# A change to a kernel

A Trainium2 kernel in raw Bass. Each change is traced through the code before it is run; then its result is given, and at the end why.

## The inputs

From the reference program:

~~~python
D_MODEL = 2048
BATCH = 1
SEQ = 256
DEPTH = 1
SSM_WIDTH = D_MODEL // 2
SSM_GROUP = 16
SSM_GROUPS = SSM_WIDTH // SSM_GROUP
SSM_STATE = 64
ATTN_WIDTH = D_MODEL - SSM_WIDTH
HEAD_DIM = 128
N_HEADS = ATTN_WIDTH // HEAD_DIM
DILATED_BRANCHES = ((128, 1), (512, 4), (2048, 16))
FFN_HIDDEN = ((8 * D_MODEL + 3 * 256 - 1) // (3 * 256)) * 256
IN_PROJ_WIDTH = SSM_WIDTH + 3 * ATTN_WIDTH
N_MOD = 6
DT_MIN = 1e-3
DT_MAX = 1e-1
NORM_EPS = 1e-6
MASK_VALUE = -1e30
CHUNK = 64
N_META = 16
D_MIX = D_MODEL
D_POOL = D_MIX // 2
POOL_WINDOWS = (2, 4, 8, 16)
N_POOL_GROUPS = len(POOL_WINDOWS)
POOL_GROUP = D_POOL // N_POOL_GROUPS
D_ATT = D_MIX - D_POOL
N_HEADS_2 = D_ATT // HEAD_DIM
D_IN = D_POOL + 3 * D_ATT + N_HEADS_2
D_FF = ((8 * D_MODEL // 3 + 255) // 256) * 256
Q_BLOCK = 128
EPS = 1e-6
_drawn_inputs = setup_inputs
def setup_inputs(seed=0):
    out = dict(first_inputs(seed))
    for name, value in second_inputs(seed + 1).items():
        if name != "x":
            out[name + "_2"] = value
    return out
def setup_inputs(seed=0):
    import zlib
    import numpy as np
    out = dict(_drawn_inputs(seed))
    spreads = {}
    factors = {'norm1_w': 8.0,
     'ssm_a_re': 64.0,
     'ssm_a_im': 64.0,
     'ssm_log_dt': 64.0,
     'ssm_b_re': 64.0,
     'ssm_b_im': 64.0,
     'ssm_c_re': 64.0,
     'ssm_c_im': 64.0,
     'q_norm_w': 8.0,
     'k_norm_w': 8.0,
     'norm2_w': 8.0,
     'ffn1_norm_2': 11.368,
     'q_norm_2': 128.667,
     'k_norm_2': 101.287,
     'ffn2_norm_2': 10.932,
     'mix_norm_2': 4.001,
     'b_forget_2': 33.024,
     'pool_scale_2': 8.0}
    for name, (base, spread) in spreads.items():
        noise = np.random.default_rng([zlib.crc32(name.encode()), seed]).standard_normal(out[name].shape)
        drawn = base * np.exp(spread * noise) if base else spread * noise
        out[name] = __import__('jax').numpy.asarray(drawn.astype(out[name].dtype))
    for name, factor in factors.items():
        out[name] = (out[name] * factor).astype(out[name].dtype)
    return out
~~~

## The kernel

This version passes the check below. Parts that the changes do not touch are left out, as marked.

~~~python
from contextlib import ExitStack
import numpy as np
import concourse.bass as bass
from concourse import mybir
F32 = mybir.dt.float32
F32R = mybir.dt.float32r
ALU = mybir.AluOpType
ACT = mybir.ActivationFunctionType
AX_X = mybir.AxisListType.X
P = 128
D = 2048
KT = D // P
QUADS = KT // 4
SEQ = 256
META = 16
T = META + SEQ
HALFW = D // 2
HEADS = HALFW // P
FF = 5632
GROUP = 512
CK = 4
# ... lines 22 to 24 left out
SSM_TILES = 64 * STATES // P
STEP = 4
STEPS = SEQ // STEP
P_PHI, P_DEC, P_ZRE, P_ZIM, P_ARE, P_AIM, P_ROWS = 0, 1, 2, 3, 4, 8, 12
EPS = 1e-6
# ... lines 30 to 35 left out
SEQ_COLS = slice(META, T)
V_C, V_N1, V_N2, V_F1, V_MIX, V_F2, V_D, V_PS, V_QK = 0, 16, 32, 48, 64, 80, 96, 104, 112
V_ROWS = 116
SHIFT1, SCALE1, GATE1, SHIFT2, SCALE2, GATE2 = 0, 16, 32, 48, 64, 80
C_IDENT, C_ONES, C_ONEHOT, C_END = 0, 128, 256, 256 + HEADS * HEADS
# ... lines 41 to 45 left out
    sel = np.zeros((HEADS, HEADS, P), np.float32)
    for h in range(HEADS):
        sel[h, h] = 1.0
    dist, mult, mask = [], [], []
# ... lines 50 to 67 left out
        self.name, self.iters, self.groups, self.cpg, self.order = name, iters, groups, cpg, order
        self.body = len(order)
        self.per = {k: order.count(k) for k in "SV"}
        self.n0 = tally["n"]
        self.before = {k: tally[k] for k in "SV"}
# ... lines 73 to 86 left out
    def add(name, iters, groups, cpg, order=None):
# ... lines 88 to 105 left out
def build(nc, a, out):
    phases = plan()
    byname = {p.name: p for p in phases}
    order = {p.name: i for i, p in enumerate(phases)}
    stack = ExitStack()
    with stack:
# ... lines 112 to 115 left out
        def at(name, shape, dt=F32, offset=None):
            n = 4 * int(np.prod(shape[1:]))
            if offset is None:
                offset = cursor[0]
                cursor[0] += (n + 63) // 64 * 64
                assert cursor[0] <= base + slab_bytes, (name, cursor[0] - base, slab_bytes)
            return nc.alloc_sbuf_tensor_at(name, shape, dt, offset=offset)
# ... lines 123 to 126 left out
        res = at("res", [P, KT, T])
        act_at = cursor[0]
        act_hi = at("act_hi", [P, KT, T], F32R)
        act_lo = at("act_lo", [P, KT, T], F32R)
        hid_at = cursor[0]
        hid_hi = at("hid_hi", [P, KT, T], F32R)
        hid_lo = at("hid_lo", [P, KT, T], F32R)
        two_at = cursor[0]
        sig = at("sig", [P, 4, T])
        val = at("val", [P, 4, T])
        proj_at = cursor[0]
        proj = at("proj", [P, 32, T])
        ssq_at = cursor[0]
        ssq = at("ssq", [P, QUADS, T])
        rstd = at("rstd", [P, T])
# ... lines 142 to 144 left out
        mod = at("mod", [P, 96])
        bada = at("bada", [P, 96])
        gain = at("gain", [P, KT])
# ... lines 148 to 150 left out
        hs = at("hs", [P, 5, 32])
        ident = const[:, C_IDENT:C_IDENT + P]
        ones = const[:, C_ONES:C_ONES + P]
        def onehot(h):
            return const[:, C_ONEHOT + HEADS * h:C_ONEHOT + HEADS * (h + 1)]
        xin = at("xin", [P, 2, D], offset=hid_at)
        metain = at("metain", [META, D], offset=hid_at + 16384)
        vin = at("vin", [V_ROWS, P], offset=hid_at + 24576)
        badain = at("badain", [96, P], offset=hid_at + 24576 + 512)
# ... lines 160 to 166 stand in the diff
                "s": [two_at, two_at + 8704], "t": [act_at, act_at + 34816]}
        def over(which, name, shape, dt=F32):
            n = (4 * int(np.prod(shape[1:])) + 63) // 64 * 64
# ... lines 170 to 172 left out
            return at(name, shape, dt, offset=o)
# ... lines 174 to 206 left out
        sel = over("m", "sel", [HEADS, HEADS, P])
# ... lines 208 to 220 left out
        proj_r = at("proj_r", [P, 32, T], F32R, offset=proj_at)
# ... lines 222 to 226 left out
        mult = at("mult", [P, 384], offset=pw_at + 4 * 384 * HEADS)
# ... lines 228 to 234 left out
        ps = stack.enter_context(nc.psum_tensor("ps", [P, 8, 512], F32))
        def sem(name):
            return stack.enter_context(nc.semaphore(name))
        raw_landed = [sem(f"raw_landed{i}") for i in range(RING)]
        hi_ready, lo_ready = sem("hi_ready"), sem("lo_ready")
        chunk_done = sem("chunk_done")
        bank_free = [sem("bank_free_a"), sem("bank_free_b")]
        sig_ready, glu_mul, hid_step, hid_ready = sem("sig_ready"), sem("glu_mul"), sem("hid_step"), sem("hid_ready")
        gate_mul, next_hi_ready = sem("gate_mul"), sem("next_hi_ready")
        act_ready = sem("act_ready")
        sq_ready, ssq_ready, ssq_sum = sem("sq_ready"), sem("ssq_ready"), sem("ssq_sum")
        ms_ready, root_ready, norm_val, norm_bias = sem("ms_ready"), sem("root_ready"), sem("norm_val"), sem("norm_bias")
        dve_link, act_link, pool_link = sem("dve_link"), sem("act_link"), sem("pool_link")
        const_in, vec_in, x_in, mix_in = sem("const_in"), sem("vec_in"), sem("x_in"), sem("mix_in")
        x_t, vec_t, vec_copied, cond_ready, mod_ready = sem("x_t"), sem("vec_t"), sem("vec_copied"), sem("cond_ready"), sem("mod_ready")
        res_in, acc_step, mod_sum, mod_read = (sem(n) for n in ("res_in", "acc_step", "mod_sum", "mod_read"))
        par_t, c_turned, c_ready = (sem(n) for n in ("par_t", "c_turned", "c_ready"))
        e_mul, e_pow, e_slot, c_mul, c_pow, c_slot = (sem(n) for n in ("e_mul", "e_pow", "e_slot", "c_mul", "c_pow", "c_slot"))
# ... lines 253 to 268 stand in the diff
        sel_turned = sem("sel_turned")
        fg_mm, fg_step, cq_t, cq_ready = sem("fg_mm"), sem("fg_step"), sem("cq_t"), sem("cq_ready")
        pooled, pmm, pm_val, pm_hi, pm_free = sem("pooled"), sem("pmm"), sem("pm_val"), sem("pm_hi"), sem("pm_free")
        out_t, out_copied, out_done = sem("out_t"), sem("out_copied"), sem("out_done")
# ... lines 273 to 275 left out
        def w_ada(c, col):
            return ada_rows[:, CK * c:CK * c + CK, bass.ds(col, GROUP)]
        def source(name):
# ... lines 279 to 296 left out
            cpg = byname[name].cpg
            per = byname[name].groups
# ... lines 299 to 308 left out
        def stream(sp, name, head=True, rest=True):
# ... lines 310 to 358 left out
        def gather(pe, acc, bank_, col):
            for m in range(4):
                mm = pe.matmul(ps[:, bank_, col + m:col + m + 1], acc[:, P * m:P * m + P], ones[:, 0:1], start=True, stop=True,
                               skip_group_check=True)
            mm.then_inc(mod_sum, 1)
# ... lines 364 to 413 left out
        def group_done(eng, p, it, g):
            eng.wait_ge(chunk_done, p.before["S"] + it * p.per["S"] + (g + 1) * p.cpg)
        def group_index(p, it, g):
            return 1 + p.g0 // 2 + g // 2 + it * (p.groups // 2)
# ... lines 418 to 425 left out
        def products(pe, name, hi, lo, cols, ready, norm=None, beside=None, within=None):
            p = byname[name]
            n = cols.stop - cols.start
            shared = name == "w_in"
            def body(it, norm=None, within=None):
                for j in range(p.per["S"]):
# ... lines 432 to 435 left out
                    if norm and j == 3:
                        norm_pe(pe, norm, 4)
                    if norm and j == 4:
                        pe.wait_ge(ms_ready, NORMS.index(norm) + 1)
                    if beside:
                        beside(it * p.per["S"] + j)
                    if c == 0:
                        pe.wait_ge(bank_free[half], group_index(p, it, g))
# ... lines 444 to 457 stand in the diff
            for it in range(p.iters if beside else 0):
                body(it)
            loop(pe, 1 if norm or within else p.iters if beside else 0, p.iters, body)
        linked = {"dve": 0, "act": 0, "pool": 0}
        def link(eng, which, ins):
            s = {"dve": dve_link, "act": act_link, "pool": pool_link}[which]
            linked[which] += 1
            ins.then_inc(s, 1)
            eng.wait_ge(s, linked[which])
        NORMS = ["norm1", "norm2", "ffn1_2", "mix_2", "ffn2_2"]
        def norm_pe(pe, name, bank_=0):
            i = NORMS.index(name)
            for g in range(QUADS):
                pe.wait_ge(ssq_ready, QUADS * i + g + 1)
                mm = pe.matmul(ps[:, bank_, 0:T], ones, ssq[:, g, :], start=(g == 0), stop=(g == QUADS - 1))
            mm.then_inc(ssq_sum, 1)
        def root_act(act, name):
            act.wait_ge(ms_ready, NORMS.index(name) + 1)
            act.activation(rstd[:, :], rtmp[:, :], ACT.Sqrt).then_inc(root_ready, 1)
        def norm_act(act, name, shift=None):
# ... lines 478 to 492 stand in the diff
            dve.tensor_scalar(rtmp[:, :], ps[:, bank_, 0:T], 1.0 / D, EPS, ALU.mult, ALU.add).then_inc(ms_ready, 1)
        def root_dve(dve, name):
            i = NORMS.index(name)
# ... lines 496 to 525 stand in the diff
        total = 0
        for nm, k in (("norm1", 4), ("mix1", 2), ("norm2", 4), ("ffn1_2", 4), ("mix_2", 4), ("ffn2_2", 4)):
            ACT0[nm] = total
            total += k
        def squares_act(act, q, count, n):
            act.activation(sig[:, :, :], res[:, 4 * q:4 * q + 4, :] if isinstance(q, int) else
                           res[:, bass.ds(4 * q, 4), :], ACT.Square).then_inc(sq_ready, 1)
        def squares_dve(dve, q, count):
            dve.wait_ge(sq_ready, count + 1)
            o = ssq[:, q, :] if isinstance(q, int) else ssq[:, bass.ds(q, 1), :].rearrange("p a n -> p (a n)")
            dve.tensor_reduce(o, sig[:, :, :].rearrange("p t n -> p n t"), AX_X, ALU.add).then_inc(ssq_ready, 1)
        LATER = {"ffn1_2": V_F1, "mix_2": V_MIX, "ffn2_2": V_F2}
# ... lines 538 to 541 left out
        def next_hi(act, name, q):
            for t in range(4):
                k = 4 * q + t
                ins = act.activation(into(name)[0][:, k, :], res[:, k, :], ACT.Copy, scale=vecs[:, LATER[name] + k:LATER[name] + k + 1])
            ins.then_inc(next_hi_ready, 1)
        def next_lo(dve, name, q):
            dve.wait_ge(next_hi_ready, QUADS * list(LATER).index(name) + q + 1)
            for t in range(4):
                k = 4 * q + t
                ins = dve.scalar_tensor_tensor(out=into(name)[1][:, k, :], in0=res[:, k, :], scalar=vecs[:, LATER[name] + k:LATER[name] + k + 1],
                                               in1=into(name)[0][:, k, :].bitcast(F32), op0=ALU.mult, op1=ALU.subtract)
            ins.then_inc(act_ready, 1)
        def squares_next_act(count, name):
            def sq_act(act, p, it, g):
                squares_of(count)(act, p, it, g)
                next_hi(act, name, g + it * p.groups)
            return sq_act
# ... lines 559 to 567 left out
        def scaled_out(dve, p, it, g):
            group_done(dve, p, it, g)
            cols = slice(0, T)
            dst = proj[:, 4 * g:4 * g + 4, cols] if isinstance(it, int) and it == 0 else \
                proj[:, bass.ds(it * (4 * p.groups) + 4 * g, 4), cols]
            dve.tensor_tensor(dst, bank(g % 2, cols), per_token(cols), ALU.mult).then_inc(bank_free[g % 2], 1)
        def step_cols(t):
            return slice(META + STEPS * t, META + STEPS * t + STEPS)
        def copy_out(act, p, it, g):
# ... lines 577 to 579 left out
            if it == 0:
                for t in range(4):
                    for j in range(STEP):
                        ins = act.activation(proj[32 * j:32 * j + 32, 4 * g:4 * g + 4, step_cols(t)],
# ... lines 584 to 642 left out
        def add_dve(scale):
            def evac(dve, p, it, g):
                cols = ffn_cols(p.name) if p.name.startswith("ffn") else SEQ_COLS
                n = cols.stop - cols.start
                group_done(dve, p, it, g)
                for m in range(4):
                    k = 4 * g + m + it * (4 * p.groups)
                    r = tile_ap(res, k, cols)
                    s = scale[1] if scale[0] == "const" else (
                        mod[:, scale[1] + k:scale[1] + k + 1] if isinstance(k, int) else mod[:, bass.ds(scale[1] + k, 1)])
                    ins = dve.scalar_tensor_tensor(out=r, in0=ps[:, 4 * (g % 2) + m, 0:n], scalar=s, in1=r,
                                                   op0=ALU.mult, op1=ALU.add)
                ins.then_inc(bank_free[g % 2], 1)
            return evac
# ... lines 657 to 691 left out
        def ffn_act(act, f, pending, last, norm=None):
            for i in range(len(PARTS)):
                pending = run_phase(act, f"{f}.up{i}", split_hi, bind(act, gate_act), pending,
                                    ahead={5: lambda: root_act(act, norm)} if norm and i == 0 else None)
                e = last if i == len(PARTS) - 1 else nothing
                pending = run_phase(act, f"{f}.down{i}", split_hi, bind(act, e), pending)
            return pending
        def mean_root(dve, norm):
            return {4: lambda: mean_dve(dve, norm, 4), 5: lambda: root_dve(dve, norm)}
        def ffn_dve(dve, f, pending, evac, last, norm=None):
            for i in range(len(PARTS)):
                up = run_phase(dve, f"{f}.up{i}", split_lo, bind(dve, gate_dve), pending, accg2 if f == "ffn1" and i == 0 else None,
                               norm=i == 0 and not norm, ahead=mean_root(dve, norm) if norm and i == 0 else None)
                def settle(up=up, p=byname[f"{f}.down{i}"]):
                    up()
                    if p.g0:
                        for h in range(2):
                            dve.wait_ge(bank_free[h], p.g0 // 2)
                pending = run_phase(dve, f"{f}.down{i}", split_lo, bind(dve, last if i == len(PARTS) - 1 else evac), settle,
                                    ahead={3: lambda: gate2_dve(dve)} if f == "ffn1" and i == 0 else None)
            return pending
        SSM_IN = 16 * 8
        BLOCKS = SSM_TILES // 4
        BASE = 5
# ... lines 716 to 885 left out
        def e_slots(act, i):
            b = i % 2
            if i >= 2:
                act.wait_ge(k_ps, i - 1)
            for h in range(2):
                for r in range(2):
                    ins = act.activation(e_view(b, h, r)[:, :, 3, h, :], bb[half_rows(h), r, four(i), :], ACT.Copy)
            ins.then_inc(e_slot, 1)
        def c_slots(act, i):
            if i:
                act.wait_ge(y_mm, i)
            for h in range(2):
                for r in range(2):
                    ins = act.activation(c_view(h, r)[:, :, 0, h, :], ctr[half_rows(h), r, four(i), :], ACT.Copy)
# ... lines 900 to 915 left out
        def ssm_act(act, m):
# ... lines 917 to 920 left out
            i, slot = ssm_turn(m, 1)
            if slot == 0 and i < BLOCKS:
# ... lines 923 to 925 left out
                act.activation(bt[:, :, :, :].rearrange("p r t n -> p r (t n)"), ps[:, 5:7, :], ACT.Copy).then_inc(bt_ready, 1)
            if slot == 1:
                if i < BLOCKS:
                    tables(act, i)
                if i:
                    act.wait_ge(k_ps, i)
                    if i >= 2:
                        act.wait_ge(y_mm, i - 1)
                    k_ = ps[0:32, 5, :].rearrange("p (t q) -> p t q", t=4)
# ... lines 935 to 948 stand in the diff
            return x.rearrange("p (o t) n -> p o (t n)", o=1).broadcast_to([P, 2, SEQ])
        def states_in(dve, i):
# ... lines 951 to 953 left out
            if i:
                dve.wait_ge(h_ready, i)
            bu = ps[:, 4, :].rearrange("p (r n) -> p r n", r=2)
            dve.tensor_tensor(flat(t1), bu, both(cs), ALU.mult)
            dve.tensor_tensor(flat(t2), bu[:, ::-1, :], both(sn), ALU.mult).then_inc(rot_step, 1)
            dve.wait_ge(rot_step, 4 * i + 1)
            dve.tensor_tensor(t1[:, 0, :, :], t1[:, 0, :, :], t2[:, 0, :, :], ALU.add)
            dve.tensor_tensor(t1[:, 1, :, :], t1[:, 1, :, :], t2[:, 1, :, :], ALU.subtract).then_inc(rot_step, 1)
            dve.wait_ge(rot_step, 4 * i + 2)
            for r in range(2):
                ins = dve.tensor_tensor_scan(flat(gg)[:, r, :], dec[:, :, :].rearrange("p t n -> p (t n)"), flat(t1)[:, r, :],
# ... lines 965 to 975 left out
        def c_powers(dve, i):
# ... lines 977 to 988 left out
            if i:
                dve.wait_ge(y_mm, i)
            for h in range(2):
                dve.tensor_tensor(c_view(h, 0)[:, :, 1:5, h, :], m0[half_rows(h)], m1[half_rows(h)], ALU.add)
                ins = dve.tensor_tensor(c_view(h, 1)[:, :, 1:5, h, :], m2[half_rows(h)], m3[half_rows(h)], ALU.subtract)
            ins.then_inc(c_pow, 1)
        def ssm_dve(dve, m):
            i, slot = ssm_turn(m, 1)
            if slot == 0 and i:
                states_out(dve, i - 1)
            if slot == 1 and i < BLOCKS:
# ... lines 1000 to 1011 stand in the diff
                    pe.wait_ge(t_ready, i - 1)
                for r in range(2):
# ... lines 1014 to 1016 left out
            if slot == 1:
                if i < BLOCKS:
                    pe.wait_ge(bt_ready, i + 1)
                    pe.wait_ge(bank_free[i // 4], group_index(byname["w_in"], 0, i // 4) + 1)
                    if i:
                        pe.wait_ge(rot_step, 4 * (i - 1) + 1)
# ... lines 1023 to 1027 left out
                if i:
# ... lines 1029 to 1031 left out
                    for t in range(4):
                        for r in range(2):
                            pe.matmul(ps[0:32, 5, P * t:P * t + P], eb[:, b, r, t, 96:P], cp[:, r, t, 0:P], start=(r == 0), stop=False)
# ... lines 1035 to 1048 stand in the diff
                    for t in range(4):
                        o = STEPS * t
                        pe.matmul(ps[:, 7, o:o + STEPS], tt[:, t, :], proj[:, i - 1, step_cols(t)], start=True, stop=False)
# ... lines 1052 to 1096 stand in the diff
            def _(sp):
                sp.dma_start(vin[V_C:V_C + 16, :], a["c"].rearrange("a (t p) -> (a t) p", p=P)).then_inc(vec_in, 16)
                for row, nm in ((V_N1, "norm1_w"), (V_N2, "norm2_w"), (V_F1, "ffn1_norm_2"), (V_MIX, "mix_norm_2"), (V_F2, "ffn2_norm_2")):
                    sp.dma_start(vin[row:row + 16, :], a[nm].rearrange("a (t p) -> (a t) p", p=P)).then_inc(vec_in, 16)
                sp.dma_start(vin[V_D:V_D + 8, :], a["ssm_d"][0].rearrange("(t g) c -> t (g c)", t=8)).then_inc(vec_in, 16)
                sp.dma_start(vin[V_PS:V_PS + 8, :], a["pool_scale_2"].rearrange("a (t p) -> (a t) p", p=P)).then_inc(vec_in, 16)
                for i, nm in enumerate(("q_norm_w", "k_norm_w", "q_norm_2", "k_norm_2")):
                    sp.dma_start(vin[V_QK + i:V_QK + i + 1, :], a[nm]).then_inc(vec_in, 16)
                sp.dma_start(badain[:, :], a["b_ada"].rearrange("a (t p) -> (a t) p", p=P)).then_inc(vec_in, 16)
                stream(sp, "ada1")
                stream(sp, "w_in")
                stream(sp, "glu", rest=False)
                sp.wait_ge(x_in, 32)
            @block.scalar
            def _(act):
# ... lines 1112 to 1139 left out
                for q in range(QUADS):
                    v = (sig, val)[q % 2]
                    if q >= 2:
                        act.wait_ge(ssq_ready, q - 1)
                    act.activation(v[:, :, :], res[:, 4 * q:4 * q + 4, :], ACT.Square).then_inc(sq_ready, 1)
                params_act(act)
                act.wait_ge(mix_in, SSM_IN)
                act.activation(cd[:, :, :, :], c_nat[:, :, :, :].rearrange("p r i (o n) -> p (r i) o n", o=1).broadcast_to([P, 16, 2, STATES]),
                               ACT.Copy).then_inc(pre_act, 1)
                act.wait_ge(c_turned, 1)
                for r in range(2):
                    for h in range(2):
                        src = ps[half_rows(h), 2 * r:2 * r + 2, :].rearrange("p b (i q) -> p (b i) q", q=32)[:, :, 16 * h:16 * h + 16]
                        ins = act.activation(ctr[half_rows(h), r, :, :], src, ACT.Copy, scale=(1.0, -1.0)[r])
                ins.then_inc(c_ready, 1)
# ... lines 1155 to 1161 stand in the diff
            def _(pool):
                ssm_pool(pool)
            @block.vector
            def _(dve):
                dve.wait_ge(cond_ready, 1)
                def ada_body(it):
                    for j in range(4):
                        condition(dve, byname["ada1"], it, j, acc_of(acc1, it), j)
# ... lines 1170 to 1185 left out
                dve.tensor_tensor(mod[:, 0:32], ps[:, 5, 0:32], bada[:, 0:32], ALU.add).then_inc(bank_free[1], 1)
                dve.wait_ge(bank_free[1], 1)
                dve.tensor_scalar(gain[:, :], mod[:, 16:32], 1.0, None, ALU.add).then_inc(bank_free[0], 1)
                dve.wait_ge(bank_free[0], 1)
                link(dve, "dve", dve.tensor_tensor(gain[:, :], gain[:, :], vecs[:, V_N1:V_N1 + 16], ALU.mult))
# ... lines 1191 to 1196 stand in the diff
            def _(pe):
                pe.wait_ge(const_in, 16)
                pe.wait_ge(vec_in, 16 * 13)
# ... lines 1200 to 1202 left out
                for q in range(QUADS):
# ... lines 1204 to 1312 left out
        def units_act(act, beside=nothing):
# ... lines 1314 to 1333 left out
        def units_dve(dve, beside=nothing):
            normed_dve(dve, 0)
            for s_ in range(len(UNITS) + 3):
# ... lines 1337 to 1349 left out
                if 1 <= s_ <= len(UNITS):
# ... lines 1351 to 1356 left out
                    link(dve, "dve", dve.scalar_tensor_tensor(out=e, in0=e, scalar=1.0, in1=mult[:, P * qt:P * qt + n], op0=ALU.mult,
                                                              op1=ALU.mult, accum_out=st[:, u, 2:3]))
                    link(dve, "dve", dve.reciprocal(st[:, u, 3:4], st[:, u, 2:3]))
                    dve.tensor_scalar(pn[:, u, 0:n], e, st[:, u, 3:4], None, ALU.mult).then_inc(p_norm, 1)
                if s_ % 2 == 0 and s_ // 2 + 1 < HEADS:
                    normed_dve(dve, s_ // 2 + 1)
                if s_ >= 3:
                    h, qt, n, keys, qs = unit(s_ - 3)
# ... lines 1365 to 1375 stand in the diff
                sp.dma_start(dil[:, 2:HEADS, :], bias[:, 2:HEADS, :]).then_inc(bias_in, 16)
            @block.scalar
            def _(act):
                factors_act(act)
                for h in range(2):
                    act.activation(proj[:, 4 * h:4 * h + 4, SEQ_COLS], proj[:, 4 * h:4 * h + 4, SEQ_COLS],
# ... lines 1382 to 1410 stand in the diff
        SPREAD_AT = {12 * (1 + n // 8) + n % 8: n for n in range(16)}
        SCORE_AT = {14 + i + 4 * (i // 8): i for i in range(16)}
# ... lines 1413 to 1811 left out
        def glu_act(act, p, it, g):
            group_done(act, p, it, g)
            if g:
                act.wait_ge(glu_mul, g)
            act.activation(sig[:, :, 0:SEQ], bank(g, SEQ_COLS), ACT.Sigmoid).then_inc(bank_free[g], 1)
        def glu_dve(dve, p, it, g):
            dve.wait_ge(bank_free[g], group_index(p, it, g) + 1)
# ... lines 1819 to 1829 stand in the diff
                    if f:
                        f()
                fs[-1](*second)
            return run
        block = nc.Block()
        with block:
            @block.sync
            def _(sp):
                stream(sp, "w_out")
                sp.dma_start(wf[:, :, :], a["w_in_2"][0][:, 4 * HALFW:4 * HALFW + HEADS].rearrange("(t p) n -> p t n", p=P)).then_inc(wf_in, 16)
                for f in ("ffn1", "ffn2"):
                    for i in range(len(PARTS)):
                        stream(sp, f"{f}.up{i}")
                        stream(sp, f"{f}.down{i}")
                mix_sp(sp)
                for i in range(len(PARTS)):
                    stream(sp, f"ffn3.up{i}")
                    stream(sp, f"ffn3.down{i}")
                for n in range(8):
                    h, g = divmod(n, 4)
                    sp.wait_ge(out_copied, n + 1)
                    sp.dma_start(out[0, P * h:P * h + P, GROUP * g:GROUP * g + GROUP], outb[:, h, GROUP * g:GROUP * g + GROUP]).then_inc(out_done, 16)
                sp.wait_ge(out_done, 16 * 8)
            @block.scalar
# ... lines 1854 to 1860 stand in the diff
                pend()
                for n in range(8):
                    h, g = divmod(n, 4)
                    act.wait_ge(out_t, n + 1)
# ... lines 1865 to 1876 stand in the diff
                def scale2():
                    dve.wait_ge(mod_sum, 20)
# ... lines 1879 to 1885 stand in the diff
                pend = ffn_dve(dve, "ffn3", pend, add_dve(("const", 0.5)), add_dve(("const", 0.5)), "ffn2_2")
# ... lines 1887 to 1900 stand in the diff
                out_products(pe)
                ffn_pe(pe, "ffn3", ACT0["ffn2_2"], "ffn2_2")
                last = byname["ffn3.down2"]
                for half in range(2):
                    pe.wait_ge(bank_free[half], 1 + last.g1 // 2)
                for n in range(8):
                    h, g = divmod(n, 4)
                    for m in range(4):
                        mm = pe.transpose(ps[:, n, P * m:P * m + P], res[:, 4 * g + m, META + P * h:META + P * h + P], ident)
                    mm.then_inc(out_t, 1)
            @block.gpsimd
            def _(pool):
                mix_pool(pool)
# ... lines 1914 to 1931 left out
~~~

## The check

Each version is built for the chip and then run in the instruction-level simulator with its race detector on. The run must end, and the outputs must be finite and agree with the reference within bounds. A version can fail by a data race, a semaphore race, a deadlock, NaN or inf, wrong values, a read of memory that it has not written, or a refusal by the build. The simulator fills memory that was never written with NaN and refuses most reads of bytes that still belong to an earlier tile.

## Change 1, to the kernel above

~~~diff
--- before.py
+++ after.py
@@ -160,7 +160,6 @@
         outb = at("outb", [P, 2, D], offset=hid_at)
         acc1 = at("acc1", [P, 8, GROUP], offset=proj_at)
         accg1 = at("accg1", [P, 2, GROUP], offset=proj_at + 28 * 4 * T)
-        ynat = at("ynat", [P, 8, T], offset=act_at + 17408)
         accg2 = at("accg2", [P, 4, GROUP], offset=proj_at)
         accb2 = at("accb2", [P, 4, GROUP], offset=proj_at + 9216)
         area = {"h": [hid_at, hid_at + 25600], "x": [hid_at + 25600, two_at], "q": [ssq_at, ssq_at + 6 * 4 * T],
@@ -253,16 +252,17 @@
         bt_ps, bt_ready, k_ps, t_ready, s_ready, y_mm = (sem(n) for n in ("bt_ps", "bt_ready", "k_ps", "t_ready", "s_ready", "y_mm"))
         fr_step, fr_ready, tab_step, tab_ready, dec_ready, dd_ready = (sem(n) for n in (
             "fr_step", "fr_ready", "tab_step", "tab_ready", "dec_ready", "dd_ready"))
-        rot_step, g_ready, h_ready, y_ready, y_nat = (sem(n) for n in ("rot_step", "g_ready", "h_ready", "y_ready", "y_nat"))
+        rot_step, g_ready, h_ready, y_ready = (sem(n) for n in ("rot_step", "g_ready", "h_ready", "y_ready"))
         hs_sq, hs_mm, hs_ms, hs_root, hs_rstd, hs_bc, hs_done = (sem(n) for n in (
             "hs_sq", "hs_mm", "hs_ms", "hs_root", "hs_rstd", "hs_bc", "hs_done"))
-        hs_read, kf_t, kf_copied, bias_in, v_half = (sem(n) for n in ("hs_read", "kf_t", "kf_copied", "bias_in", "v_half"))
+        hs_read, sel_in, kf_t, kf_copied, bias_in, v_half = (sem(n) for n in ("hs_read", "sel_in", "kf_t", "kf_copied", "bias_in", "v_half"))
         v_t, v_copied = sem("v_t"), sem("v_copied")
         score, logit, negmax, expd, wgt, p_norm, p_t, p_copied, pv, pv_hi, pv_free = (sem(n) for n in (
             "score", "logit", "negmax", "expd", "wgt", "p_norm", "p_t", "p_copied", "pv", "pv_hi", "pv_free"))
         pre_act, pre_pool, par_ready, inverse = sem("pre_act"), sem("pre_pool"), sem("par_ready"), sem("inverse")
         gelu_done, y_split, pool_zero = sem("gelu_done"), sem("y_split"), sem("pool_zero")
         wf_split, wf_in = sem("wf_split"), sem("wf_in")
+        norm_tile, res_tile, sq_tile, sum_tile = (sem(n) for n in ("norm_tile", "res_tile", "sq_tile", "sum_tile"))
         tile_done, tile_free = sem("tile_done"), sem("tile_free")
         heads_squared, heads_summed, heads_read, heads_root, heads_rstd, heads_spread, heads_normed = (sem(n) for n in (
             "heads_squared", "heads_summed", "heads_read", "heads_root", "heads_rstd", "heads_spread", "heads_normed"))
@@ -444,14 +444,17 @@
                     if ready(c) is not None:
                         pe.wait_ge(*ready(c))
                     pe.wait_ge(lo_ready, p.before["S"] + it * p.per["S"] + j + 1)
-                    for t in range(CK):
-                        k = CK * c + t
-                        for m in range(4):
+                    final = name == "w_out" and it == p.iters - 1 and j == p.per["S"] - 1
+                    for t, m in [(t, m) for m in range(4) for t in range(CK)] if final else [(t, m) for t in range(CK) for m in range(4)]:
+                            k = CK * c + t
                             o = out_tile(name, half, m, n)
                             whi, wlo = w_hi[j % 2][:, t, P * m:P * m + P], w_lo[j % 2][:, t, P * m:P * m + P]
-                            pe.matmul(o, whi, hi[:, k, cols], start=(k == 0 and not (shared and m % 2)), stop=False)
-                            pe.matmul(o, whi, lo[:, k, cols], start=False, stop=False)
-                            mm = pe.matmul(o, wlo, hi[:, k, cols], start=False, stop=(k == CK * p.cpg - 1 and not (shared and m % 2 == 0)))
+                            hi_, lo_ = (hi[:, k, cols], lo[:, k, cols]) if not callable(hi) else hi(k)
+                            pe.matmul(o, whi, hi_, start=(k == 0 and not (shared and m % 2)), stop=False)
+                            pe.matmul(o, whi, lo_, start=False, stop=False)
+                            mm = pe.matmul(o, wlo, hi_, start=False, stop=(k == CK * p.cpg - 1 and not (shared and m % 2 == 0)))
+                            if final and t == CK - 1 and m < 3:
+                                mm.then_inc(norm_tile, 1)
                     mm.then_inc(chunk_done, 1)
             if norm or within:
                 body(0, norm, within)
@@ -478,15 +481,10 @@
             i = NORMS.index(name)
             if name != "norm1":
                 root_act(act, name)
-            if shift is not None:
-                n = {"norm1": 0, "norm2": 1}[name]
-                for q in range(QUADS):
-                    v = (val, sig)[q % 2]
-                    act.wait_ge(norm_val, QUADS * i + q + 1)
-                    for t in range(4):
-                        ins = act.activation(v[:, t, :], v[:, t, :], ACT.Identity,
-                                             bias=mod[:, shift + 4 * q + t:shift + 4 * q + t + 1])
-                    ins.then_inc(norm_bias, 1)
+            n = {"norm1": 0, "norm2": 1}[name]
+            for k in range(KT):
+                act.wait_ge(norm_val, KT * n + k + 1)
+                act.activation(act_hi[:, k, :], (val, sig)[k // 4 % 2][:, k % 4, :], ACT.Identity, bias=mod[:, shift + k:shift + k + 1]).then_inc(norm_bias, 1)
         def mean_dve(dve, name, bank_=0):
             i = NORMS.index(name)
             dve.wait_ge(ssq_sum, i + 1)
@@ -496,30 +494,25 @@
             dve.wait_ge(root_ready, i + 1)
             link(dve, "dve", dve.reciprocal(rstd[:, :], rstd[:, :]))
         def norm_dve(dve, name, weight, w0, shift, second):
-            i = NORMS.index(name)
             if name != "norm1":
                 mean_dve(dve, name)
                 root_dve(dve, name)
-            def scaled(q):
+            n = {"norm1": 0, "norm2": 1}[name]
+            for q in range(QUADS):
                 v = (val, sig)[q % 2]
                 if q >= 2:
                     dve.wait_ge(act_ready, ACT0[name] + q - 1)
                 for t in range(4):
                     k = 4 * q + t
-                    ins = dve.scalar_tensor_tensor(out=v[:, t, :], in0=res[:, k, :], scalar=weight[:, w0 + k:w0 + k + 1],
-                                                   in1=rstd[:, :], op0=ALU.mult, op1=ALU.mult)
-                ins.then_inc(norm_val, 1)
-            scaled(0)
-            for q in range(QUADS):
-                if q + 1 < QUADS:
-                    scaled(q + 1)
-                v = (val, sig)[q % 2]
-                s = slice(4 * q, 4 * q + 4)
-                dve.wait_ge(norm_val, QUADS * i + q + 1)
-                if shift is not None:
-                    dve.wait_ge(norm_bias, QUADS * {"norm1": 0, "norm2": 1}[name] + q + 1)
-                link(dve, "dve", dve.tensor_copy(act_hi[:, s, :], v[:, :, :]))
-                dve.tensor_tensor(act_lo[:, s, :], v[:, :, :], act_hi[:, s, :].bitcast(F32), ALU.subtract).then_inc(act_ready, 1)
+                    dve.scalar_tensor_tensor(out=v[:, t, :], in0=res[:, k, :], scalar=weight[:, w0 + k:w0 + k + 1],
+                                             in1=rstd[:, :], op0=ALU.mult, op1=ALU.mult).then_inc(norm_val, 1)
+                for t in range(4):
+                    k = 4 * q + t
+                    dve.wait_ge(norm_val, KT * n + k + 1)
+                    dve.wait_ge(norm_bias, KT * n + k + 1)
+                    ins = dve.scalar_tensor_tensor(out=act_lo[:, k, :], in0=v[:, t, :], scalar=mod[:, shift + k:shift + k + 1],
+                                                   in1=act_hi[:, k, :].bitcast(F32), op0=ALU.add, op1=ALU.subtract)
+                ins.then_inc(act_ready, 1)
                 if q == 0:
                     second()
         ACT0 = {}
@@ -935,14 +928,17 @@
                     for j in range(STEP):
                         ins = act.activation(tt[32 * j:32 * j + 32, :, 32 * j:P], k_[:, :, 0:P - 32 * j], ACT.Copy)
                     ins.then_inc(t_ready, 1)
+                if i + 1 < BLOCKS:
+                    e_slots(act, i + 1)
             if slot == 2:
                 if i:
                     act.wait_ge(y_mm, i)
-                    act.activation(proj[:, i - 1, SEQ_COLS], ps[:, 7, 0:SEQ], ACT.Copy).then_inc(y_ready, 1)
+                    for j in range(STEP):
+                        for t in range(4):
+                            ins = act.activation(proj[32 * t:32 * t + 32, i - 1, META + j:T:STEP], ps[32 * j:32 * j + 32, 7, STEPS * t:STEPS * t + STEPS], ACT.Copy)
+                    ins.then_inc(y_ready, 1)
                 if i < BLOCKS:
                     c_slots(act, i)
-                if i + 1 < BLOCKS:
-                    e_slots(act, i + 1)
         def flat(x):
             return x.rearrange("p r t n -> p r (t n)")
         def both(x):
@@ -1000,12 +996,22 @@
                 states_in(dve, i)
             if slot == 2 and i < BLOCKS:
                 c_powers(dve, i)
+        def small_sums(pe, m, i):
+            if i >= 2:
+                pe.wait_ge(y_ready, i - 1)
+            if m in GATE1_AT:
+                g = GATE1_AT.index(m)
+                pe.wait_ge(acc_step, CK * (byname["w_in"].before["V"] + 4 * g + 4))
+                gather(pe, accg1[:, g % 2, :], 7, SEQ + 4 * g)
+            if m in HEADS_AT:
+                heads_pe(pe, m)
         def ssm_pe(pe, m):
             i, slot = ssm_turn(m, 0)
+            if slot == 0 and i == BLOCKS:
+                small_sums(pe, m, i)
             if slot == 0 and i < BLOCKS:
                 b = i % 2
-                if m - 1 in HEADS_AT:
-                    pe.wait_ge(hs_read, HEADS_AT.index(m - 1) + 1)
+                small_sums(pe, m, i)
                 pe.wait_ge(e_pow, 2 * i + 2)
                 pe.wait_ge(e_slot, i + 1)
                 if i >= 2:
@@ -1035,14 +1041,8 @@
                         mm = pe.matmul(ps[0:32, 5, P * t:P * t + 32], ident[:, 32 * t:32 * t + 32], dd[:, 32 * t:32 * t + 32], start=False, stop=True)
                     mm.then_inc(k_ps, 1)
             if slot == 2:
-                if m in HEADS_AT:
-                    heads_pe(pe, m)
                 if i >= 2:
                     pe.wait_ge(y_ready, i - 1)
-                if m in GATE1_AT:
-                    g = GATE1_AT.index(m)
-                    pe.wait_ge(acc_step, CK * (byname["w_in"].before["V"] + 4 * g + 4))
-                    gather(pe, accg1[:, g % 2, :], 7, SEQ + 4 * g)
                 if i:
                     pe.wait_ge(t_ready, i)
                     pe.wait_ge(h_ready, i)
@@ -1052,45 +1052,43 @@
                         for r in range(2):
                             mm = pe.matmul(ps[:, 7, o + 1:o + STEPS], cp[:, r, t, 32:160], hh[:, r, t, 0:STEPS - 1], start=False, stop=(r == 1))
                     mm.then_inc(y_mm, 1)
-        HEADS_AT = (19, 22, 25, 28)
-        def squares_at(m):
-            return {17: 0, 20: 1, 23: 2, 26: 3}.get(m)
+        HEADS_AT = (17, 20, 23, 26)
         def heads_act(act, m):
-            if m - 1 in HEADS_AT:
-                n = HEADS_AT.index(m - 1)
-                act.wait_ge(hs_mm, n + 1)
-                dst = hs[:, 0, 16 * (n // 2):16 * (n // 2) + 16].rearrange("p (s h) -> p h s", s=2)[:, 4 * (n % 2):4 * (n % 2) + 4, :]
-                act.activation(dst, ps[:, 6, 0:8].rearrange("p (h s) -> p h s", s=2), ACT.Copy).then_inc(hs_read, 1)
-            n = squares_at(m)
+            n = {14: 0, 18: 1, 22: 2, 25: 3}.get(m)
             if n is not None:
                 act.wait_ge(bank_free[n % 2], group_index(byname["w_in"], (n + 2) // 2, n % 2) + 1)
                 if n:
                     act.wait_ge(hs_mm, n)
                 act.activation(proj[:, 24:28, SEQ_COLS], proj[:, 8 + 4 * n:12 + 4 * n, SEQ_COLS], ACT.Square).then_inc(hs_sq, 1)
-            if m == 30:
+            if m == 31:
                 act.wait_ge(hs_ms, 1)
                 act.activation(hs[:, 2, :], hs[:, 1, :], ACT.Sqrt).then_inc(hs_root, 1)
+        def sums_act(act, m):
+            if m == 29:
+                act.wait_ge(hs_mm, 4)
+                act.wait_ge(y_mm, BLOCKS - 1)
+                act.activation(hs[:, 0, :], ps[:, 7, SEQ + 32:SEQ + 64], ACT.Copy).then_inc(hs_read, 1)
         def heads_pe(pe, m):
             n = HEADS_AT.index(m)
             pe.wait_ge(hs_sq, n + 1)
-            pe.wait_ge(bt_ready, (m - BASE) // 3 + 1)
             for e in range(4):
                 for s_ in range(2):
-                    mm = pe.matmul(ps[:, 6, 2 * e + s_:2 * e + s_ + 1], proj[:, 24 + e, META + P * s_:META + P * s_ + P], ones[:, 0:1],
+                    c = SEQ + 32 + 16 * (n // 2) + 8 * s_ + 4 * (n % 2) + e
+                    mm = pe.matmul(ps[:, 7, c:c + 1], proj[:, 24 + e, META + P * s_:META + P * s_ + P], ones[:, 0:1],
                                    start=True, stop=True, skip_group_check=True)
             mm.then_inc(hs_mm, 1)
         def heads_dve(dve, m):
             if m == 30:
-                dve.wait_ge(hs_read, 4)
+                dve.wait_ge(hs_read, 1)
                 dve.tensor_scalar(hs[:, 1, :], hs[:, 0, :], 1.0 / P, EPS, ALU.mult, ALU.add).then_inc(hs_ms, 1)
-            if m == 31:
+            if m == 32:
                 dve.wait_ge(hs_root, 1)
                 link(dve, "dve", dve.reciprocal(hs[:, 2, :], hs[:, 2, :]))
                 link(dve, "dve", dve.tensor_tensor(hs[:, 3, :], hs[:, 2, :], hs[:, 2, :], ALU.mult))
                 link(dve, "dve", dve.tensor_tensor(hs[:, 3, :], hs[:, 3, :], hs[:, 1, :], ALU.mult))
                 link(dve, "dve", dve.tensor_scalar(hs[:, 3, :], hs[:, 3, :], -0.5, 1.5, ALU.mult, ALU.add))
                 dve.tensor_tensor(hs[:, 4, :], hs[:, 2, :], hs[:, 3, :], ALU.mult).then_inc(hs_rstd, 1)
-        GATE1_AT = (7, 10, 13, 16, 22, 25, 28)
+        GATE1_AT = (5, 8, 14, 17, 20, 26, 29)
         block = nc.Block()
         with block:
             @block.sync
@@ -1155,7 +1153,7 @@
                 params_turned(act)
                 root_act(act, "norm1")
                 flush = run_phase(act, "w_in", split_hi, bind(act, copy_out), lambda: norm_act(act, "norm1", 0), peel=4,
-                                  beside=lambda m: (ssm_act(act, m), heads_act(act, m)))
+                                  beside=lambda m: (sums_act(act, m), ssm_act(act, m), heads_act(act, m)))
                 ssm_act(act, 32)
                 flush()
             @block.gpsimd
@@ -1191,6 +1189,7 @@
                 run_phase(dve, "w_in", split_lo, nothing, lambda second: norm_dve(dve, "norm1", gain, 0, 0, second), gate1_acc(dve), norm=True,
                           peel=4, beside=lambda m: (ssm_dve(dve, m), heads_dve(dve, m)))
                 ssm_dve(dve, 32)
+                heads_dve(dve, 32)
                 dve.wait_ge(mod_sum, 16)
                 dve.tensor_tensor(mod[:, GATE1:GATE1 + 32], ps[:, 7, SEQ:SEQ + 32], bada[:, GATE1:GATE1 + 32], ALU.add)
             @block.tensor
@@ -1365,11 +1364,21 @@
                     dve.wait_ge(pv_hi, s_ - 2)
                     dve.tensor_tensor(act_lo[:, 8 + h, qs], ps[:, 6 + (s_ - 3) % 2, 0:P], act_hi[:, 8 + h, qs].bitcast(F32),
                                       ALU.subtract).then_inc(pv_free, 1)
+        def y_halves(dve, s_):
+            if s_ == 11:
+                dve.wait_ge(gelu_done, 2)
+            if s_ in (11, 13):
+                s = slice(2 * (s_ - 11), 2 * (s_ - 11) + 4)
+                dve.tensor_copy(act_hi[:, s, SEQ_COLS], proj[:, s, SEQ_COLS]).then_inc(y_split, 1)
+            if s_ in (12, 14):
+                s = slice(2 * (s_ - 12), 2 * (s_ - 12) + 4)
+                dve.wait_ge(y_split, s_ - 11)
+                dve.tensor_tensor(act_lo[:, s, SEQ_COLS], proj[:, s, SEQ_COLS], act_hi[:, s, SEQ_COLS].bitcast(F32), ALU.subtract).then_inc(y_split, 1)
         block = nc.Block()
         with block:
             @block.sync
             def _(sp):
-                sp.dma_start(sel[:, :, :], a["sel"].rearrange("a (h p) -> a h p", h=HEADS)).then_inc(mix_in, 16)
+                sp.dma_start(sel[:, :, :], a["sel"].rearrange("a (h p) -> a h p", h=HEADS)).then_inc(sel_in, 16)
                 bias = a["dilated"].rearrange("p (h n) -> p h n", h=HEADS)
                 sp.dma_start(dil[:, 0:2, :], bias[:, 0:2, :]).then_inc(mix_in, 16)
                 sp.dma_start(mult[:, :], a["mult"]).then_inc(mix_in, 16)
@@ -1382,29 +1391,21 @@
                                    ACT.Gelu_apprx_tanh).then_inc(gelu_done, 1)
                 v_act(act)
                 units_act(act)
-            @block.gpsimd
-            def _(pool):
-                pool.wait_ge(gelu_done, 2)
-                for j in range(STEP):
-                    for t in range(4):
-                        ins = pool.tensor_scalar(ynat[32 * t:32 * t + 32, :, META + j:T:STEP], proj[32 * j:32 * j + 32, 0:8, step_cols(t)], 1.0, None, ALU.mult)
-                ins.then_inc(y_nat, 1)
             @block.vector
             def _(dve):
                 v_dve(dve)
-                dve.wait_ge(mix_in, SSM_IN + 48)
-                units_dve(dve)
+                dve.wait_ge(mix_in, SSM_IN + 32)
+                units_dve(dve, lambda s_: y_halves(dve, s_))
             @block.tensor
             def _(pe):
                 factors_pe(pe)
                 v_pe(pe, (0, 1))
-                pe.wait_ge(mix_in, SSM_IN + 48)
+                pe.wait_ge(sel_in, 16)
                 pe.wait_ge(kf_copied, 1)
                 spread_pe(pe, 0)
                 v_pe(pe, (2, 3))
                 units_pe(pe)
-        y_lo = hid_hi[:, 8:16, :]
-        MIX2 = SSM_IN + 16 * 7
+        MIX2 = SSM_IN + 16 * 6
         MIX_TILES = (8, 16, 24, 12, 20, 28, 4, 0)
         OUT_K = (2, 1, 3, 0)
         SUM_AT = {6: 0, 10: 1, 18: 2, 22: 3}
@@ -1819,11 +1820,39 @@
             s_ = slice(4 * g, 4 * g + 4)
             if g:
                 dve.wait_ge(act_ready, ACT0["mix1"] + g)
-            dve.tensor_tensor(val[:, :, 0:SEQ], sig[:, :, 0:SEQ], ynat[:, s_, SEQ_COLS], ALU.mult).then_inc(glu_mul, 1)
+            dve.tensor_tensor(val[:, :, 0:SEQ], sig[:, :, 0:SEQ], proj[:, s_, SEQ_COLS], ALU.mult).then_inc(glu_mul, 1)
             dve.wait_ge(glu_mul, g + 1)
-            link(dve, "dve", dve.tensor_copy(act_hi[:, s_, SEQ_COLS], val[:, :, 0:SEQ]))
-            dve.tensor_tensor(act_lo[:, s_, SEQ_COLS], val[:, :, 0:SEQ], act_hi[:, s_, SEQ_COLS].bitcast(F32),
-                              ALU.subtract).then_inc(act_ready, 1)
+            hi = proj_r[:, 24 + 4 * g:28 + 4 * g, SEQ_COLS]
+            link(dve, "dve", dve.tensor_copy(hi, val[:, :, 0:SEQ]))
+            dve.tensor_tensor(proj_r[:, s_, SEQ_COLS], val[:, :, 0:SEQ], hi.bitcast(F32), ALU.subtract).then_inc(act_ready, 1)
+        def scale2_pe(pe, m):
+            p = byname["w_out"]
+            if m == 14:
+                pe.wait_ge(bank_free[0], group_index(p, 1, 0) + 1)
+            for g in {14: (0, 1, 2), 15: (3,)}.get(m, ()):
+                pe.wait_ge(acc_step, CK * (p.before["V"] + 4 * g + 4))
+                gather(pe, accb2[:, g, :], 1, 4 * g)
+        def last_add(dve):
+            p = byname["w_out"]
+            for m in range(4):
+                k = 12 + m
+                if m < 3:
+                    dve.wait_ge(norm_tile, m + 1)
+                else:
+                    group_done(dve, p, 1, 1)
+                r = res[:, k, SEQ_COLS]
+                dve.scalar_tensor_tensor(out=r, in0=ps[:, 4 + m, 0:SEQ], scalar=mod[:, GATE1 + k:GATE1 + k + 1], in1=r,
+                                         op0=ALU.mult, op1=ALU.add).then_inc(res_tile if m < 3 else bank_free[1], 1)
+        def last_squares(act):
+            p = byname["w_out"]
+            act.wait_ge(ssq_ready, 2 * QUADS - 1)
+            for m in range(4):
+                act.wait_ge(*((res_tile, m + 1) if m < 3 else (bank_free[1], group_index(p, 1, 1) + 1)))
+                act.activation(sig[:, m, :], res[:, 12 + m, :], ACT.Square).then_inc(sq_tile if m < 3 else sq_ready, 1)
+        def first_mixed(k):
+            if k < 8:
+                return proj_r[:, 24 + k, SEQ_COLS], proj_r[:, k, SEQ_COLS]
+            return act_hi[:, k, SEQ_COLS], act_lo[:, k, SEQ_COLS]
         def then(*fs):
             def run(*second):
                 for f in fs[:-1]:
@@ -1854,7 +1883,7 @@
             def _(act):
                 pend = run_phase(act, "glu", split_hi, bind(act, glu_act), None)
                 pend = run_phase(act, "w_out", split_hi, bind(act, squares_of(4)), pend)
-                pend = ffn_act(act, "ffn1", then(pend, lambda: norm_act(act, "norm2", 48)), squares_next_act(8, "ffn1_2"))
+                pend = ffn_act(act, "ffn1", then(lambda: last_squares(act), lambda: norm_act(act, "norm2", 48)), squares_next_act(8, "ffn1_2"))
                 pend = ffn_act(act, "ffn2", pend, squares_next_act(12, "mix_2"), "ffn1_2")
                 pend = mix_act_all(act, pend)
                 pend = ffn_act(act, "ffn3", pend, nothing, "ffn2_2")
@@ -1865,12 +1894,6 @@
                     act.activation(outb[:, h, GROUP * g:GROUP * g + GROUP], ps[:, n, :], ACT.Copy).then_inc(out_copied, 1)
             @block.vector
             def _(dve):
-                dve.wait_ge(y_nat, 1)
-                for g in range(2):
-                    hi, lo = slice(4 * g, 4 * g + 4), slice(8 + 4 * g, 12 + 4 * g)
-                    link(dve, "dve", dve.tensor_copy(hid_hi[:, hi, SEQ_COLS], ynat[:, hi, SEQ_COLS]))
-                    dve.tensor_tensor(hid_hi[:, lo, SEQ_COLS], ynat[:, hi, SEQ_COLS], hid_hi[:, hi, SEQ_COLS].bitcast(F32),
-                                      ALU.subtract).then_inc(y_split, 1)
                 pend = run_phase(dve, "glu", split_lo, bind(dve, glu_dve), None)
                 gate1 = with_squares(4, add_dve(("mod", 32)))
                 pend = run_phase(dve, "w_out", split_lo, bind(dve, gate1), pend, accb2)
@@ -1879,7 +1902,7 @@
                     link(dve, "dve", dve.tensor_tensor(gain[:, :], ps[:, 1, 0:16], bada[:, SCALE2:SCALE2 + 16], ALU.add))
                     link(dve, "dve", dve.tensor_scalar(gain[:, :], gain[:, :], 1.0, None, ALU.add))
                     link(dve, "dve", dve.tensor_tensor(gain[:, :], gain[:, :], vecs[:, V_N2:V_N2 + 16], ALU.mult))
-                pend = ffn_dve(dve, "ffn1", then(pend, scale2, lambda second: norm_dve(dve, "norm2", gain, 0, 48, second)), add_dve(("mod", 80)),
+                pend = ffn_dve(dve, "ffn1", then(scale2, lambda: last_add(dve), lambda second: norm_dve(dve, "norm2", gain, 0, 48, second)), add_dve(("mod", 80)),
                                squares_next_dve(8, "ffn1_2", add_dve(("mod", 80))))
                 pend = ffn_dve(dve, "ffn2", pend, add_dve(("const", 0.5)), squares_next_dve(12, "mix_2", add_dve(("const", 0.5))), "ffn1_2")
                 pend = mix_dve_all(dve, pend)
@@ -1887,14 +1910,15 @@
                 pend()
             @block.tensor
             def _(pe):
-                products(pe, "glu", hid_hi, y_lo, SEQ_COLS, lambda c: (y_split, c + 1))
-                products(pe, "w_out", act_hi, act_lo, SEQ_COLS, lambda c: (act_ready, ACT0["mix1"] + c + 1) if c < 2 else None)
-                p = byname["w_out"]
-                pe.wait_ge(bank_free[0], group_index(p, 1, 0) + 1)
-                for g in range(4):
-                    pe.wait_ge(acc_step, CK * (p.before["V"] + 4 * g + 4))
-                    gather(pe, accb2[:, g, :], 1, 4 * g)
-                norm_pe(pe, "norm2")
+                products(pe, "glu", act_hi, act_lo, SEQ_COLS, lambda c: (y_split, 2 * c + 2))
+                products(pe, "w_out", first_mixed, None, SEQ_COLS, lambda c: (act_ready, ACT0["mix1"] + c + 1) if c < 2 else None,
+                         beside=lambda m: scale2_pe(pe, m))
+                for g in range(QUADS - 1):
+                    pe.wait_ge(ssq_ready, QUADS + g + 1)
+                    pe.matmul(ps[:, 0, 0:T], ones, ssq[:, g, :], start=(g == 0), stop=False)
+                for m in range(4):
+                    pe.wait_ge(*((sq_tile, m + 1) if m < 3 else (sq_ready, 2 * QUADS)))
+                    pe.matmul(ps[:, 0, 0:T], ones, sig[:, m, :], start=False, stop=(m == 3)).then_inc(*((ssq_ready, 1) if m == 2 else (ssq_sum, 1) if m == 3 else (sum_tile, 1)))
                 ffn_pe(pe, "ffn1", ACT0["norm2"])
                 ffn_pe(pe, "ffn2", ACT0["ffn1_2"], "ffn1_2")
                 mix_products(pe)
~~~

### Trace

1. Hunks in order.
- `ynat`, `y_nat` removed; new semaphores `sel_in`, `norm_tile`, `res_tile`, `sq_tile`, `sum_tile`.
- `products`: last `w_out` chunk runs m-outer and increments `norm_tile`; `hi` may be callable.
- `norm_act`/`norm_dve`: per tile k, ScalarE writes `act_hi`, VectorE writes `act_lo`; `norm_val`, `norm_bias` count 16 per norm.
- `ssm_act`: `e_slots` moves to slot 1; bank 7 is copied permuted into `proj[:, i-1]`.
- `small_sums`: gathers and head sums go to bank 7 at slot 0; new `HEADS_AT`, `GATE1_AT`, `sums_act`; `heads_dve` at 32.
- `y_halves` writes `act_hi`/`act_lo` tiles 0..7; `sel` lands on `sel_in`; `mix_in` counts drop by 16; the Pool block goes.
- `glu_dve` writes `proj_r`; `scale2_pe`, `last_add`, `last_squares`, `first_mixed`; norm2 is summed by explicit matmuls.

2. Norm counts. VectorE tile k increments `norm_val` to 16n+k+1; ScalarE waits for that value and increments `norm_bias`; VectorE waits for both before `act_lo[:, k]`. Is `val` rewritten at q=2 while read? `dve.wait_ge(act_ready, ACT0[name] + 1)` needs the q=0 `act_lo` pass, which followed `norm_bias` 4. Closed. The printed callers are norm1 and norm2 only, so n is defined.

3. Turn mapping. The old `(m - BASE) // 3 + 1` and the new lists give PE slot 0 at m = 5+3i. All of (5, 8, 14, 17, 20, 26, 29) and (17, 20, 23, 26) are such values; m=29 is i=8. SSM_TILES = 64*64/128 = 32 gives BLOCKS = 8, so `i == BLOCKS` at m=29, if STATES is 64. With `ssm_turn(m, 1)` and the closing `ssm_act(act, 32)`, ScalarE lags by one: slot 0 at 6+3i, slot 1 at 7+3i, slot 2 at 8+3i. `ssm_turn` itself is left out.

4. Bank 7, y copy against PE. ScalarE at m=8+3i waits `y_mm` i, copies, raises `y_ready` to i. PE wrote that at m=7+3i. PE's next step, m=8+3i, is slot 0 of i+1 and waits `y_ready` (i+1)-1 = i before any gather or head matmul. For i+1=1 (m=8) no copy has begun: ScalarE's first is at m=11, and PE at m=11 waits `y_ready` 1. Slot 2 keeps its own `y_ready` wait. At m=8+3i `heads_act` follows the copy, and `hs_sq` n+1 comes from m=14, 18, 22, 25, each before PE's 17, 20, 23, 26; its `hs_mm` n comes from 17, 20, 23, each earlier. No cycle there.

5. `sums_act` at m=29 reads `ps[:, 7, 288:320]`. Columns c = 288+16(n//2)+8s+4(n%2)+e cover 288..319, matching the old `(s h)` layout of `hs[:, 0]`. It waits `hs_mm` 4 and `y_mm` 7 (PE m=28). Can PE's m=29 gather overlap it? That gather waits `y_ready` 7, raised by the copy issued after `sums_act` on ScalarE at m=29. The Trainium skill, PSUM — Partial Sum Buffer, calls the ScalarE queue strict FIFO, so the read belongs to an earlier instruction than the increment; the call order in `beside` is what closes this. Do the `start=True` gathers harm y? They come at slot 0, between y groups, and clear bits only, so data in columns 256..319 stays. Seven gathers give columns 256..283; the final read of 256..287 and `mod_sum` 16 are unchanged in count.

6. `e_slots(act, i+1)` at slot 1 waits `k_ps` i when i≥1, the same value the lines above it wait for. At i=0 there is no wait on either placement; buffer b=1 is fresh. `ctr`-side `c_slots` is unmoved.

7. Permuted y copy. Old path: bank 7 partition group j, columns 64t.. went to the same place in `proj`, then Pool moved it to group t, columns `META + j:T:STEP`. The new copy does the two moves at once: 64 elements each side, 32 partitions at quadrant starts. `proj[:, i-1]` is the moving operand of the y matmuls, all finished at `y_mm` i. Gelu is elementwise, so the layout does not matter to it.

8. `y_halves`. s_=11 copies tiles 0:4 after `gelu_done` 2 (`y_split` 1); s_=12 waits 1, raises 2; s_=13 tiles 4:8 raises 3; s_=14 waits 3, raises 4. PE's `glu` waits 2c+2 = 2, 4. UNITS has 16 entries by `SCORE_AT`, so s_ reaches 18. Attention writes tiles 8+h only. Whether areas "t" over `act_at` are live in this block, and where `units_dve` calls `beside`, is left out.

9. `mix_in`. This block now adds `dil[0:2]` and `mult`: SSM_IN+32, both waited by VectorE; `MIX2` falls from 7 to 6 transfers, consistent. PE no longer waits for `dil`/`mult`; whether `units_pe` reads them is left out.

10. `glu_dve`. hi goes to `proj_r` 24+4g..27+4g, lo over `proj_r` 4g..; the read of `proj[:, s_]` finished at `glu_mul` g+1. `first_mixed(k<8)` reads 24+k and k. Does `accb2` collide? It spans bytes 9216..17407 of `proj`; tile 7 ends at 8703 and tile 24 starts at 26112. `accg2` at 0..8191 is written in ffn1, after `w_out` ends. `accg1` at tile 28 died in the first block. k = CK * c + t comes from Python loops, so k is an int; with `beside` set all iterations are unrolled, so `it` is one too.

11. `scale2_pe`. Sixteen chunks; iteration 1 group 0 is m=8..11 on banks 0..3, group 1 is m=12..15 on banks 4..7. At m=14 PE waits for the evacuation of banks 0..3, then gathers into bank 1. `run_phase` is left out; `mean_root` keys 4 and 5 suggest evacuation comes within a few chunks, so before chunk 14. `acc_step` up to 16 V chunks at m=15 depends on the unseen S/V order. `scale2` waits `mod_sum` 20, reached at m=15, before the last chunk's matmuls.

12. Last chunk. Bank 4+m completes after t=3 and raises `norm_tile` m+1; VectorE reads bank 4+m while PE writes 5+m, a different bank provided `out_tile` gives one bank per m, as `add_dve` assumes. m=3 uses `group_done` and raises `bank_free[1]`, replacing the dropped `pend`.

13. Norm2 counts. Norm1 leaves `ssq_ready` 4; three `w_out` groups bring 7 = 2*4-1, which `last_squares` waits before rewriting `sig`. `sq_ready` goes 7 to 8 at m=3. The eighth `ssq_ready` comes from PE's m=2 matmul, after waits at 5, 6, 7; `ssq_sum` becomes 2 at m=3. Later counts (8, 12) hold. Is an early eighth increment harmful? VectorE rewrites `sig` at q=1 only after `root_dve`, which follows `ssq_sum` 2. Bank 0 was freed at m=14; VectorE's read of bank 1 is another bank. The group has one start and one stop. ffn1's first writes to banks 0..3 follow `act_ready`, after the bank 0 and bank 1 reads. `sum_tile` is only incremented.

14. Weighing. No printed line shows a fault; every changed count agrees. The riskiest new access is the `sums_act` read of bank 7 against PE's m=29 gather, closed by `pe.wait_ge(y_ready, i - 1)` with `sums_act` issued ahead of the copy. Residual risk is a data race or stall in unseen `run_phase`, `units_pe` or area "t". A pass is expected.

Verdict before the run: it passes the check (chance of passing: 66 in 100).

### Result

The version passed the check. It also gave the right result on a Trainium2 chip.

## Why change 1 passed

A near version failed with a data race:

~~~text
PsumBankConflict: PSUM bank conflict (core 0): Activation READ(ps) and the earlier DVE READ(ps) both use PSUM bank 7, partitions 0-31, and nothing orders them: the earlier instruction is DVE instruction #474 and engine Activation is only synchronized with DVE instructions through #464.
Prior Instruction I-2256 : DVE TensorScalarPtr wait:S[y_mm]>=8 out=[dt.float32@hs_76_set+32:[[160, 128], [1, 32]]] in=[dt.float32@ps_set+3872:[[4096, 128], [1, 32]], 0.0078125, 0.000001] op0=AluOpType.mult reverse0=False op1=AluOpType.add reverse1=False apply_transpose=False is_tensor_scalar_addr=False is_scalar_tensor_tensor=False is_tensor_tensor_scan=False negate_second_output=False  update:S[hs_ms]++1
[cut]
~~~

From that version to this one (the hunks that bear on the fault; one other is left out):

~~~diff
--- before.py
+++ after.py
@@ -1061,7 +1061,12 @@
                     act.wait_ge(hs_mm, n)
                 act.activation(proj[:, 24:28, SEQ_COLS], proj[:, 8 + 4 * n:12 + 4 * n, SEQ_COLS], ACT.Square).then_inc(hs_sq, 1)
-            if m == 32:
+            if m == 31:
                 act.wait_ge(hs_ms, 1)
                 act.activation(hs[:, 2, :], hs[:, 1, :], ACT.Sqrt).then_inc(hs_root, 1)
+        def sums_act(act, m):
+            if m == 29:
+                act.wait_ge(hs_mm, 4)
+                act.wait_ge(y_mm, BLOCKS - 1)
+                act.activation(hs[:, 0, :], ps[:, 7, SEQ + 32:SEQ + 64], ACT.Copy).then_inc(hs_read, 1)
         def heads_pe(pe, m):
             n = HEADS_AT.index(m)
@@ -1074,8 +1079,8 @@
             mm.then_inc(hs_mm, 1)
         def heads_dve(dve, m):
+            if m == 30:
+                dve.wait_ge(hs_read, 1)
+                dve.tensor_scalar(hs[:, 1, :], hs[:, 0, :], 1.0 / P, EPS, ALU.mult, ALU.add).then_inc(hs_ms, 1)
             if m == 32:
-                dve.wait_ge(hs_mm, 4)
-                dve.wait_ge(y_mm, BLOCKS)
-                dve.tensor_scalar(hs[:, 1, :], ps[:, 7, SEQ + 32:SEQ + 64], 1.0 / P, EPS, ALU.mult, ALU.add).then_inc(hs_ms, 1)
                 dve.wait_ge(hs_root, 1)
                 link(dve, "dve", dve.reciprocal(hs[:, 2, :], hs[:, 2, :]))
@@ -1149,7 +1154,6 @@
                 root_act(act, "norm1")
                 flush = run_phase(act, "w_in", split_hi, bind(act, copy_out), lambda: norm_act(act, "norm1", 0), peel=4,
-                                  beside=lambda m: (ssm_act(act, m), heads_act(act, m)))
+                                  beside=lambda m: (sums_act(act, m), ssm_act(act, m), heads_act(act, m)))
                 ssm_act(act, 32)
-                heads_act(act, 32)
                 flush()
             @block.gpsimd
~~~

The weak place is PSUM bank 7, which now holds the y results, the gathers and the head sums. The Trainium skill, PSUM — Partial Sum Buffer, states the rule: two engines on one bank × quadrant at once collide, reads against reads and disjoint columns included. The message applies the same rule.

The near version let VectorE read the sums directly: `dve.tensor_scalar(hs[:, 1, :], ps[:, 7, SEQ + 32:SEQ + 64], ...)`. That is I-2256: offset 3872 = 7·512 + 288, wait `y_mm>=8`. The ScalarE partner is not printed. It is likely the last y copy in `ssm_act(act, 32)`, which also starts on `y_mm` 8. If so, both waited only for TensorE; the message states that nothing orders the two reads. That version on a chip: not run.

Here `sums_act` makes the read on ScalarE, the engine of the y copies, at m=29. It waits for `hs_mm` 4 and `y_mm` 7, so TensorE's writes up to m=28 are complete. It is called ahead of `ssm_act`, whose copies raise `y_ready` to 7, the value that TensorE's m=29 gather waits for. VectorE takes `hs[:, 0, :]` from SBUF after `hs_read` 1. The y copy stands in both versions; VectorE's remaining bank 7 read follows `mod_sum` 16, and its order against that copy lies in left-out lines.

The trace in hindsight. Step 5 decided it: it picked `sums_act`, with columns 288..319, `hs_mm` 4, `y_mm` 7 and `y_ready` 7 all right. It tested bank 7 only against TensorE. It never set ScalarE against VectorE, the pair that broke the near version, and passed VectorE's read after `mod_sum` 16 on count alone. Its order of the read before `y_ready` rested on the FIFO queue, which gives issue order. Step 3 inferred `ssm_turn` and `STATES`; step 8 guessed 16 units from `SCORE_AT`; steps 11 and 12 leaned on unseen `run_phase` and `out_tile`. The pass settles the doubts about `run_phase`, `units_pe` and area "t" for the check.

To carry over. When a change moves a small result into a PSUM bank already in use, list every engine that touches that bank and check each pair, reader against reader included. Two readers on different engines that wait for the same matmul semaphore are not ordered against each other.
